# A change to a kernel

A Trainium2 kernel in raw Bass. Each change is traced through the code before it is run; then its result is given, and at the end why.

## The inputs

From the reference program:

~~~python
D_MODEL = 1024
BATCH = 1
SEQ = 512
DEPTH = 2
GLA_HEADS = 4
GLA_DK = D_MODEL // 2 // GLA_HEADS
GLA_DV = D_MODEL // GLA_HEADS
GLA_GATE_RANK = 16
GLA_TAU = 16.0
GLA_CHUNK = 64
SWA_HEADS = 16
SWA_KV_HEADS = 2
SWA_HD = 64
WINDOW = 128
SWA_BLOCK = 128
N_BUCKETS = 32
MAX_DISTANCE = 128
PEER_HEADS = 8
PEER_NKEYS = 128
PEER_NEXPERTS = PEER_NKEYS * PEER_NKEYS
PEER_QDIM = 256
PEER_TOPK = 16
PEER_TOKEN_BLOCK = 128
EPS = 1e-6
GLA_QK_W = GLA_HEADS * GLA_DK
GLA_V_W = GLA_HEADS * GLA_DV
SWA_Q_W = SWA_HEADS * SWA_HD
SWA_KV_W = SWA_KV_HEADS * SWA_HD
SPLIT_SIZES = (GLA_QK_W, GLA_QK_W, GLA_V_W, GLA_GATE_RANK, GLA_V_W, SWA_Q_W, SWA_KV_W, SWA_KV_W, D_MODEL, D_MODEL)
IN_W = GLA_QK_W * 2 + GLA_V_W * 2 + GLA_GATE_RANK + SWA_Q_W + SWA_KV_W * 2 + D_MODEL * 2
kernel_name = 'hybrid_gla_swa_peer_block'
_drawn_inputs = setup_inputs
def setup_inputs(seed: int = 0) -> dict:
    key = jax.random.key(seed)
    ks = jax.random.split(key, 21)
    f32 = jnp.float32
    nrm = lambda k, shape, s: jax.random.normal(k, shape, f32) * s
    L, D = DEPTH, D_MODEL
    return {
        'x': nrm(ks[0], (BATCH, SEQ, D), 1.0),
        'c': nrm(ks[1], (BATCH, D), 1.0),
        'w_ada': nrm(ks[2], (L, D, 6 * D), 0.5 * D ** -0.5),
        'b_ada': nrm(ks[3], (L, 6 * D), 0.02),
        'norm1_g': 1.0 + nrm(ks[4], (L, D), 0.02),
        'w_in': nrm(ks[5], (L, D, IN_W), D ** -0.5),
        'gla_gate_w2': nrm(ks[6], (L, GLA_GATE_RANK, GLA_QK_W), GLA_GATE_RANK ** -0.5),
        'gla_gate_b': nrm(ks[7], (L, GLA_QK_W), 0.1),
        'gla_norm_g': 1.0 + nrm(ks[8], (L, GLA_DV), 0.02),
        'swa_qnorm_g': 1.0 + nrm(ks[9], (L, SWA_HD), 0.02),
        'swa_knorm_g': 1.0 + nrm(ks[10], (L, SWA_HD), 0.02),
        'swa_sinks': nrm(ks[11], (L, SWA_HEADS), 0.5),
        'rel_bias': nrm(ks[12], (N_BUCKETS, SWA_HEADS), 0.2),
        'w_up_a': nrm(ks[13], (L, GLA_V_W, D), GLA_V_W ** -0.5),
        'w_up_b': nrm(ks[14], (L, SWA_Q_W, D), SWA_Q_W ** -0.5),
        'w_out': nrm(ks[15], (L, D, D), D ** -0.5),
        'norm2_g': 1.0 + nrm(ks[16], (L, D), 0.02),
        'peer_wq': nrm(ks[17], (L, D, PEER_HEADS * PEER_QDIM), D ** -0.5),
        'peer_subkeys': nrm(ks[18], (L, 2, PEER_NKEYS, PEER_QDIM // 2), (PEER_QDIM // 2) ** -0.5),
        'peer_u': nrm(ks[19], (L, PEER_NEXPERTS, D), D ** -0.5),
        'peer_v': nrm(ks[20], (L, PEER_NEXPERTS, D), 1.0),
    }
def setup_inputs(seed=0):
    import zlib
    import numpy as np
    out = dict(_drawn_inputs(seed))
    spreads = {}
    factors = {'gla_norm_g': 3.495, 'swa_qnorm_g': 7.51, 'swa_knorm_g': 6.515, 'swa_sinks': 53.692}
    for name, (base, spread) in spreads.items():
        noise = np.random.default_rng([zlib.crc32(name.encode()), seed]).standard_normal(out[name].shape)
        drawn = base * np.exp(spread * noise) if base else spread * noise
        out[name] = __import__('jax').numpy.asarray(drawn.astype(out[name].dtype))
    for name, factor in factors.items():
        out[name] = (out[name] * factor).astype(out[name].dtype)
    return out
~~~

## The kernel

This version passes the check below. Parts that the changes do not touch are left out, as marked.

~~~python
from contextlib import ExitStack
import numpy as np
import concourse.bass as bass
from concourse import mybir
ALU = mybir.AluOpType
ACT = mybir.ActivationFunctionType
F32 = mybir.dt.float32
F32R = mybir.dt.float32r
U32 = mybir.dt.uint32
AX_X = mybir.AxisListType.X
P = 128
DEPTH, SEQ, D = 2, 512, 1024
TT = SEQ // P
KC = D // P
GH, DK, DV, CHUNK = 4, 128, 256, 64
SH, HD = 16, 64
EPS = 1e-6
NEG = -1.0e30
LOWEST = -3.0e38
# ... lines 20 to 26 stand in the diff
U_VE = U_U + NK
N_SPLIT = U_VE + NK
N_ADA1 = 2 * KC
N_ADA2 = N_ADA - N_ADA1
RAW = 4
ORDER_OF = []
for _l in range(DEPTH):
# ... lines 34 to 36 left out
    for _m in range(U_MIXB + 2, U_OUT + 2, 2):
        _o += [("w", _m), ("w", _m + 1)]
        if _l < DEPTH - 1:
            _o += [("a", _m - U_MIXB - 2), ("a", _m - U_MIXB - 1)]
    _o += [("w", m) for m in range(U_OUT + 2, U_WQ + 2)]
# ... lines 42 to 47 stand in the diff
ORDER = {m: n for n, (m, _) in enumerate(COLUMN_UNITS)}
DONE = {}
for _m, _e in COLUMN_UNITS:
    DONE[_m] = (_e, sum(1 for k, e in COLUMN_UNITS if e == _e and k <= _m))
# ... lines 52 to 57 stand in the diff
    i = np.arange(P)
    c[:, C_IDENT:C_IDENT + P] = np.eye(P)
    c[:, C_IOTA:C_IOTA + P] = i[None, :]
    c[:, C_SCAN:C_SCAN + SEQ] = (np.arange(SEQ) % CHUNK != 0)[None, :]
    same = i[:, None] // CHUNK == i[None, :] // CHUNK
# ... lines 63 to 68 stand in the diff
    dist = 255 - np.arange(384)
    return np.broadcast_to(np.where((dist >= 0) & (dist < 128), 0.0, NEG), (P, 384)).astype(np.float32)
def bucket_onehot():
    dist = 255 - np.arange(384)
# ... lines 73 to 80 left out
class Chain:
    def __init__(self, eng, sem):
        self.eng, self.sem, self.n, self.off = eng, sem, 0, 0
    def __call__(self, ins):
        self.n += 1
        ins.then_inc(self.sem, 1)
        self.eng.wait_ge(self.sem, self.off + self.n)
    def enter(self, i, per):
        self.saved, self.per = self.n, per
        self.off, self.n = i * per + self.saved, 0
    def leave(self, count):
        assert self.n == self.per, self.n
        self.off, self.n = 0, self.saved + count * self.per
# ... lines 94 to 101 stand in the diff
    x = at("x", 0, [P, TT, D])
    raw = at("raw", 16, [P, RAW, 1024])
# ... lines 104 to 107 left out
    const = at("const", 80, [P, N_CONST])
    grow = at("grow", 84.5, [P, 2, D])
# ... lines 110 to 113 left out
    Z = 94.875
# ... lines 115 to 147 left out
    part = at("part", Z + 8, [P, 2, SEQ])
# ... lines 149 to 161 left out
    best = at("best", Z + 68, [P, TT, PH, TOPK])
# ... lines 163 to 165 left out
    picked = at("picked", Z + 73, [P, 3, PICKS])
    gden = at("gden", Z + 74.5, [P, 16])
    match = at("match", Z + 76, [P, PH * TOPK, TOPK])
    pair_s = at("pair_s", Z + 84, [P, TT, 2, P])
# ... lines 170 to 187 stand in the diff
    band = at("band", 48, [P, SH, 384])
    ident = const[:, C_IDENT:C_IDENT + P]
    iota = const[:, C_IOTA:C_IOTA + P]
    with ExitStack() as ctx:
        ps = ctx.enter_context(nc.psum_tensor("ps", [P, 8, 512], F32))
        def sem(name):
            return ctx.enter_context(nc.semaphore(name))
        raw_loaded = [sem(f"raw_loaded{b}") for b in range(RAW)]
        ada_used, hi_ready, lo_ready, unit_used = sem("ada_used"), sem("hi_ready"), sem("lo_ready"), sem("unit_used")
        c_loaded, ada_first_loaded = sem("c_loaded"), [sem(f"ada_first_loaded{b}") for b in range(4)]
        col_act, col_dve, row_done = sem("col_act"), sem("col_dve"), sem("row_done")
# ... lines 199 to 207 left out
        x_ready, root_mm, spread_ready = sem("x_ready"), sem("root_mm"), sem("spread_ready")
        gate_mm, soft, decay, decay_exp, keys_ready, tail_mm, tail_ready = (
            sem("gate_mm"), sem("soft"), sem("decay"), sem("decay_exp"),
            sem("keys_ready"), sem("tail_mm"), sem("tail_ready"))
        attn_mm, attn_ready, upd_mm, state_ready, o_mm, o_sq, o_ms, o_rstd, o_done = (
            sem("attn_mm"), sem("attn_ready"), sem("upd_mm"), sem("state_ready"), sem("o_mm"), sem("o_sq"),
            sem("o_ms"), sem("o_rstd"), sem("o_done"))
        tr_mm, tr_hi, tr_done = sem("tr_mm"), sem("tr_hi"), sem("tr_done")
        sq_ready, sq_mm, sq_inv, sq_root, sqk_ready, vs_mm, vs_ready = (
            sem("sq_ready"), sem("sq_mm"), sem("sq_inv"), sem("sq_root"), sem("sqk_ready"), sem("vs_mm"), sem("vs_ready"))
        logit_mm, logit_ready, prob_ready, pT_mm, pT_ready, os_mm, os_ready = (
            sem("logit_mm"), sem("logit_ready"), sem("prob_ready"), sem("pT_mm"), sem("pT_ready"), sem("os_mm"),
            sem("os_ready"))
# ... lines 221 to 239 stand in the diff
        def _(sp):
            def load(place, b):
# ... lines 242 to 260 stand in the diff
            sp.dma_start(mask_s[:], mask_in).then_inc(consts_loaded, 16)
            sp.dma_start(const[:], const_in).then_inc(consts_loaded, 16)
            sp.dma_start(cols[:], cols_in).then_inc(consts_loaded, 16)
            sp.dma_start(x[:], x_in).then_inc(x_loaded, 16)
            for n in range(N_ADA1):
                if n == 12:
                    for h in range(SH):
# ... lines 268 to 275 stand in the diff
                sp.dma_start(rows[:], rows_in[l]).then_inc(params_loaded, 16)
                load_listed(l, 0, RAW)
                if l == 0:
                    sp.wait_ge(band_stored, 16 * SH)
                sp.dma_start(w2[:], w2_in[l]).then_inc(w2_loaded, 16)
# ... lines 281 to 290 left out
                for h in range(SH - 4):
                    load_listed(l, at_head, at_head + 3)
                    at_head += 3
                    sp.wait_ge(bias_free, l * 13 + h + 2)
                    load_bias(h + 4)
                queries = PLACE[l]["w", U_WQ + RAW] - START[l]
                load_listed(l, at_head, queries)
# ... lines 298 to 341 stand in the diff
            sp.wait_ge(out_stored, 16 * TT)
        @block.scalar
        def _(act):
            step = Chain(act, act_step)
            def copy(o, i):
                return act.activation(o, i, ACT.Copy)
            def split_at(l, m, r, s, b):
                act.wait_ge(raw_loaded[b], (r + 1) * 16)
# ... lines 350 to 357 stand in the diff
                act.wait_ge(unit_used, used(l, m))
# ... lines 359 to 365 left out
                elif m in (U_V + 3, U_V + 7):
                    dh = (m - U_V) // 4
                    copy(v_g[:, :, dh * 512:dh * 512 + 512], ps[:, 4:8, :]).then_inc(row_done, 1)
                elif m in (U_R + 3, U_R + 7):
                    dh = (m - U_R) // 4
# ... lines 371 to 425 left out
            def transposed_hi(dst, count):
                for c in range(KC):
                    act.wait_ge(tr_mm, count + c + 1)
# ... lines 429 to 435 stand in the diff
            for l in range(DEPTH):
# ... lines 437 to 521 left out
                for m in range(U_WQ, U_U):
                    n = m - U_WQ
                    act.wait_ge(unit_used, used(l, m))
# ... lines 525 to 527 left out
                    copy(q_hi[:, n % 2, :], ps[:, ORDER[m] % 2, :]).then_inc(qhi_ready, 1)
# ... lines 529 to 545 stand in the diff
                for tt in range(TT):
                    def gate_exp(b):
                        if b == 1:
# ... lines 549 to 596 stand in the diff
                s = b % 2 if s is None else s
# ... lines 598 to 626 stand in the diff
                o = ps[0:width, bank, :]
                for c in range(KC):
# ... lines 629 to 633 left out
                    mm = pe.matmul(o, w_hi[:, s, w], mov_lo[:, c, :], start=False, stop=c == KC - 1)
                mm.then_inc(unit_used, 1)
            def row_unit(q, bank0, s, sta_hi, sta_lo):
                for kk in range(2):
                    w = slice(kk * 512, kk * 512 + 512)
                    for tt in range(TT):
                        t = slice(tt * P, tt * P + P)
                        first, last = q == 0 and kk == 0, q == 3 and kk == 1
                        o = ps[:, bank0 + tt, :]
                        pe.matmul(o, sta_hi[:, 2 * q + kk, t], w_hi[:, s, w], start=first, stop=False)
                        pe.matmul(o, sta_hi[:, 2 * q + kk, t], w_lo[:, s, w], start=False, stop=False)
# ... lines 645 to 651 stand in the diff
                    if eng == "act":
                        pe.wait_ge(col_act, l * ACT_DONE + count)
# ... lines 654 to 656 left out
            def unit(l, m):
                if m in ORDER:
# ... lines 659 to 668 left out
                            ready = dict(arriving=tr_done, before=l * 2 * KC + KC)
# ... lines 670 to 676 stand in the diff
            def norm(k):
                for c in range(KC):
# ... lines 679 to 682 left out
                    for tt in range(TT):
                        mm = pe.transpose(ps[:, 4 + c % 4, tt * P:(tt + 1) * P], xn[:, tt, c * P:(c + 1) * P], ident)
                    mm.then_inc(xT_mm, 1)
            def transposed(src, count):
                for c in range(KC):
                    if c >= 4:
                        pe.wait_ge(tr_done, count + c - 3)
                    for tt in range(TT):
# ... lines 691 to 697 stand in the diff
                    pe.wait_ge(band_out, h - 1)
                pe.matmul(ps[:, h % 2, 0:384], rel[:, h:h + 1].to_broadcast([32, P]), onehot[:], start=True, stop=True
                          ).then_inc(band_mm, 1)
            for l in range(DEPTH):
# ... lines 702 to 704 left out
                pe.wait_ge(w2_loaded, (l + 1) * 16)
                pe.wait_ge(col_act, l * ACT_DONE + DONE[U_LR][1])
                def gate(h):
# ... lines 708 to 807 left out
                def values(h):
# ... lines 809 to 812 left out
                    for b in range(TT):
# ... lines 814 to 816 left out
                        mm = pe.matmul(o, pT[:, h % 2, 2 * b + 1, :], v_s[:, b, kv], start=b == 0, stop=True)
# ... lines 818 to 833 left out
                for m in range(U_MIXB + 1, U_OUT):
                    unit(l, m)
                    if m == U_MIXB + 1:
                        pe.wait_ge(diag_ready, l + 1)
                        for j in range(16):
                            mm = pe.matmul(ps[:, 4 + j // 4, j % 4 * P:j % 4 * P + P], const[:, C_ONES:C_ONES + P],
                                           diag[:, j, :], start=True, stop=True)
# ... lines 841 to 847 stand in the diff
                        pe.wait_ge(row_dve, l + 1)
                    row_unit(q, 4, m % 2, h_hi, h_lo)
                norm(2 * l + 1)
                def score(n):
# ... lines 852 to 857 left out
                    for tt in range(TT):
# ... lines 859 to 862 left out
                        mm = pe.matmul(o, q_lo[:, n % 2, t], sub_hi[:, k], start=False, stop=True)
                    mm.then_inc(score_mm, 1)
# ... lines 865 to 868 left out
                score(15)
# ... lines 870 to 921 stand in the diff
            tt_op = dve.tensor_tensor
            def settle(ins):
                step(ins)
                dve.sem_inc(fence, 1)
            def norm(k, before_scale=None):
# ... lines 927 to 936 left out
                for c in range(0, KC + 2, 2):
                    if c < KC:
# ... lines 939 to 941 left out
                        dve.tensor_scalar(hf[:, c % 4, :], ps[:, 4 + c % 4, :], mod[:, scale0 + c:scale0 + c + 1],
                                          mod[:, shift0 + c:shift0 + c + 1], ALU.mult, ALU.add).then_inc(hf_ready, 1)
# ... lines 944 to 946 left out
            def norm_lo(k, c):
                dve.wait_ge(hhi_ready, k * KC + c + 1)
                tt_op(h_lo[:, c, :], hf[:, c % 4, :], h_hi[:, c, :].bitcast(F32), ALU.subtract).then_inc(h_ready, 1)
            def transposed_lo(dst, hi, count):
# ... lines 951 to 957 stand in the diff
                tt_op(band[:, h, :], ps[:, h % 2, 0:384], mask_s[:], ALU.add).then_inc(band_out, 1)
            def modulation_unit(w, row, n):
# ... lines 960 to 966 stand in the diff
                dve.wait_ge(silu_ready, 1)
                for n in range(N_ADA1):
# ... lines 969 to 1000 left out
            for l in range(DEPTH):
# ... lines 1002 to 1174 left out
                with dve.Fori(0, PH) as i:
# ... lines 1176 to 1178 left out
                    for tt in range(TT):
                        ins = tt_op(cand[:, tt, :].rearrange("p (a b) -> p a b", a=TOPK),
                                    s1[:, tt, :].unsqueeze(2).to_broadcast([P, TOPK, TOPK]),
                                    s2[:, tt, :].unsqueeze(1).to_broadcast([P, TOPK, TOPK]), ALU.add)
                    settle(ins)
                    top16(lambda j: cand[:, j, :], lambda j: rest[:, j, :], lambda j: pair_t[:, j, 0, :],
                          lambda j: pair_i[:, j, 0, :], TT)
# ... lines 1186 to 1196 stand in the diff
                        if b == 0:
# ... lines 1198 to 1205 stand in the diff
                            if side == 0:
                                step(dve.tensor_scalar(half_i[:], src, 4, None, ALU.logical_shift_right))
# ... lines 1208 to 1210 left out
                            step(tt_op(match[:], iota16, half_f[:].unsqueeze(2).to_broadcast([P, PICKS, TOPK]),
                                       ALU.is_equal))
# ... lines 1213 to 1293 stand in the diff
_INS = ["stream", "x", "c", "cols", "rows", "w2", "sub", "rel", "onehot", "mask", "const"]
def lay_out(x, c, w_ada, b_ada, norm1_g, w_in, gla_gate_w2, gla_gate_b, gla_norm_g, swa_qnorm_g, swa_knorm_g,
# ... lines 1296 to 1305 left out
    stream = np.empty((N_ADA1 + START[DEPTH], P, 1024), f)
# ... lines 1307 to 1309 left out
    row = np.empty((DEPTH, P, DV + SH), f)
    at = np.cumsum([0, 512, 512, 1024, 16, 1024, 1024, 128, 128, 1024, 1024])
# ... lines 1312 to 1316 left out
        for gate, up in ((ga, w_up_a[l]), (gb, w_up_b[l])):
            units.append(np.stack([columns(gate), columns(up)], 1).reshape(2 * KC, P, 1024))
        units += [rows(w_out[l]), columns(peer_wq[l])]
        split = np.concatenate(units)
        for (kind, k), place in PLACE[l].items():
# ... lines 1322 to 1331 left out
        row[l] = np.concatenate([gla_norm_g[l], swa_sinks[l]])[None, :]
# ... lines 1333 to 1352 left out
~~~

## The check

Each version is built for the chip and then run in the instruction-level simulator with its race detector on. The run must end, and the outputs must be finite and agree with the reference within bounds. A version can fail by a data race, a semaphore race, a deadlock, NaN or inf, wrong values, a read of memory that it has not written, or a refusal by the build. The simulator fills memory that was never written with NaN and refuses most reads of bytes that still belong to an earlier tile.

## Change 1, to the kernel above

~~~diff
--- before.py
+++ after.py
@@ -20,7 +20,7 @@
 GLA_TAU = 16.0
 PH, NK, TOPK = 8, 128, 16
 PICKS = PH * TOPK
-GT = 64
+VB = 6
 N_ADA = 6 * KC
 U_Q, U_K, U_LR, U_V, U_R, U_SQ, U_SK, U_SV, U_MIXA, U_MIXB = 0, 4, 8, 9, 17, 25, 33, 35, 36, 52
 U_OUT, U_WQ, U_U = 68, 76, 92
@@ -42,6 +42,7 @@
     ORDER_OF.append(_o + [("w", m) for m in range(U_WQ + 2, N_SPLIT)])
 START = [sum(len(o) for o in ORDER_OF[:_l]) for _l in range(DEPTH + 1)]
 PLACE = [{u: START[_l] + p for p, u in enumerate(ORDER_OF[_l])} for _l in range(DEPTH)]
+SLOT = [{u: p - NK * _l for u, p in PLACE[_l].items()} for _l in range(DEPTH)]
 COLUMN_UNITS = ([(m, "act") for m in range(U_Q, U_V)] + [(m, "act") for m in range(U_SQ, U_MIXA)]
                 + [(m, "act" if m % 2 == 0 else "dve") for m in range(U_MIXA, U_OUT)]
                 + [(m, "dve") for m in range(U_WQ, U_U)] + [(m, "act") for m in range(U_U, U_VE)])
@@ -52,6 +53,7 @@
 ACT_DONE = sum(1 for _, e in COLUMN_UNITS if e == "act")
 DVE_DONE = sum(1 for _, e in COLUMN_UNITS if e == "dve")
 C_IDENT, C_IOTA, C_SCAN, C_CAUSAL, C_HEADS, C_ONES, N_CONST = 0, 128, 256, 768, 896, 1024, 1152
+C_TOKEN = C_HEADS + 64
 V_N1, V_N2, V_BADA, V_GB, V_QN, V_KN, N_COLS = 0, 8, 16, 64, 68, 69, 70
 def constants():
     c = np.zeros((P, N_CONST), np.float32)
@@ -63,6 +65,7 @@
     c[:, C_CAUSAL:C_CAUSAL + P] = same & (i[:, None] <= i[None, :])
     c[:, C_HEADS + 18] = (i < HD) / HD
     c[:, C_HEADS + 19] = (i >= HD) / HD
+    c[:, C_TOKEN:C_TOKEN + TT] = i[:, None] + P * np.arange(TT)[None, :]
     c[:, C_ONES:C_ONES + P] = 1.0
     return c
 def band_mask():
@@ -94,8 +97,9 @@
 def trunk(nc, stream, x_in, c_in, cols_in, rows_in, w2_in, sub_in, rel_in, onehot_in, mask_in, const_in,
           out):
     band_d = nc.dram_tensor("band_bias", (SH, P * 384), F32, kind="Internal").ap()
-    act_d = nc.dram_tensor("expert_act", (NK, P, SEQ), F32, kind="Internal").ap()
-    gate_d = nc.dram_tensor("expert_gate", (SEQ // GT, P, NK, GT), F32, kind="Internal").ap()
+    act_d = nc.dram_tensor("expert_act", (NK * P * SEQ, 1), F32, kind="Internal").ap()
+    act_units = act_d.rearrange("(i j t) o -> i j (t o)", i=NK, j=P)
+    down_d = [nc.dram_tensor(f"expert_down{l}", (NK * P, D), F32, kind="Internal").ap() for l in range(DEPTH)]
     base = (nc.sbuf_base + 31) // 32 * 32
     def at(name, kb, shape, dt=F32):
         return nc.alloc_sbuf_tensor_at(name, shape, dt, offset=base + int(kb * 1024))
@@ -170,18 +174,13 @@
     pair_t = at("pair_t", Z + 88, [P, TT, 2, TOPK])
     pair_i = at("pair_i", Z + 88.5, [P, TT, 2, TOPK], U32)
     pair_r = at("pair_r", Z + 89, [P, TT, 2, P])
-    g_round = at("g_round", Z + 14, [P, TT, P], F32R)
-    idxT = at("idxT", Z + 100, [P, TT, 4, P])
-    gatebuf = at("gatebuf", Z + 36, [P, 2, NK, GT])
-    hot_j = at("hot_j", Z + 0, [P, 2, 4, P], F32R)
-    hot_i = at("hot_i", Z + 4, [P, 2, 4, 2, P], F32R)
-    pick = at("pick", Z + 12, [P, 4, P])
-    same_i = at("same_i", Z + 108, [P, 2, 4, P])
-    y = at("y", Z + 0, [P, TT, D])
-    g_hi = at("g_hi", Z + 16, [P, 2, 8, SEQ], F32R)
-    g_lo = at("g_lo", Z + 48, [P, 2, 8, SEQ], F32R)
-    a_in = at("a_in", Z + 80, [P, 4, 2, SEQ])
-    g_in = at("g_in", Z + 96, [P, 4, SEQ // GT, 2, GT])
+    e_act = at("e_act", Z + 100, [P, TT, PICKS], U32)
+    e_row = at("e_row", Z + 102, [P, TT, PICKS], U32)
+    gate = at("gate", Z + 104, [P, TT, PICKS])
+    acts = at("acts", Z + 106, [P, TT, PICKS])
+    e_id = at("e_id", Z + 75, [P, PICKS])
+    down = [at(f"down{b}", Z + 4 * b, [P, D]) for b in range(VB)]
+    y = at("y", Z + 24, [P, 2, D])
     rel = at("rel", Z + 96, [32, SH])
     onehot = at("onehot", Z + 96.5, [32, 384])
     mask_s = at("mask_s", Z + 98, [P, 384])
@@ -221,19 +220,17 @@
         mixed_sum, mixed_hi, mixed_ready, row_dve = sem("mixed_sum"), sem("mixed_hi"), sem("mixed_ready"), sem("row_dve")
         sub_loaded, subhi_ready, sub_ready, qhi_ready, score_mm, score_ready = (
             sem("sub_loaded"), sem("subhi_ready"), sem("sub_ready"), sem("qhi_ready"), sem("score_mm"), sem("score_ready"))
-        gexp_in, gexp, picked_ready, pick_mm, ghi_ready, idx_ready = (
-            sem("gexp_in"), sem("gexp"), sem("picked_ready"), sem("pick_mm"), sem("ghi_ready"), sem("idx_ready"))
-        hot_ready, hot_used, gate_ready, gate_stored = (sem("hot_ready"), sem("hot_used"), sem("gate_ready"),
-                                                        [sem("gate_stored0"), sem("gate_stored1")])
+        gexp_in, gexp, index_ready, gate_ready = sem("gexp_in"), sem("gexp"), sem("index_ready"), sem("gate_ready")
         gel_stored = [sem("gel_stored0"), sem("gel_stored1")]
-        ag_loaded, w_prod, w_hi_ready, w_ready = ([sem(f"ag_loaded{b}") for b in range(4)], sem("w_prod"),
-                                                  sem("w_hi_ready"), sem("w_ready"))
-        y_done, out_ready, out_stored = sem("y_done"), sem("out_ready"), sem("out_stored")
+        down_stored, down_used = sem("down_stored"), sem("down_used")
+        acts_got = [sem(f"acts_got{tt}") for tt in range(TT)]
+        down_got = [sem(f"down_got{b}") for b in range(VB)]
+        out_ready, out_stored = sem("out_ready"), sem("out_stored")
         act_step, dve_step, fence = sem("act_step"), sem("dve_step"), sem("fence")
-        y_zero, same_ready, w2_loaded = sem("y_zero"), sem("same_ready"), sem("w2_loaded")
+        w2_loaded = sem("w2_loaded")
         block = ctx.enter_context(nc.Block())
         def used(l, m):
-            return l * N_SPLIT + m + 3
+            return l * U_VE + m + 3
         def ada_count(l, n):
             return N_ADA1 + l * N_ADA + (n - N_ADA1 if n >= N_ADA1 else N_ADA2 + n) + 1
         @block.sync
@@ -242,19 +239,27 @@
                 sp.dma_start(raw[:, b, :], stream[bass.ds(place, 1)].rearrange("o p f -> p (o f)")
                              ).then_inc(raw_loaded[b], 16)
             def load_split(l, m, b):
-                sp.wait_ge(lo_ready, m + (l * N_SPLIT - RAW + 1))
+                sp.wait_ge(lo_ready, m + (l * U_VE - RAW + 1))
                 load(m + (PLACE[l]["w", 0 + U_U] - U_U + N_ADA1), b)
             def load_listed(l, first, last):
                 for p in range(first, last):
-                    place = START[l] + p
-                    if place >= RAW:
-                        l0 = l if p >= RAW else l - 1
-                        kind, k = ORDER_OF[l0][p - RAW]
+                    n = SLOT[l][ORDER_OF[l][p]]
+                    if n >= RAW:
+                        l0, p0 = (l, p - RAW) if p >= RAW else (l - 1, len(ORDER_OF[l - 1]) - NK + p - RAW)
+                        kind, k = ORDER_OF[l0][p0]
                         if kind == "w":
-                            sp.wait_ge(lo_ready, l0 * N_SPLIT + k + 1)
+                            sp.wait_ge(lo_ready, l0 * U_VE + k + 1)
                         else:
                             sp.wait_ge(ada_used, ada_count(l0, k))
-                    load(N_ADA1 + place, place % RAW)
+                    load(N_ADA1 + START[l] + p, n % RAW)
+                    if p >= RAW and 0 <= p - RAW < NK:
+                        copy_down(l, p - RAW)
+            def copy_down(l, n):
+                unit = stream[N_ADA1 + PLACE[l]["w", U_VE] + n].rearrange("p (k c) -> p k c", k=2)
+                g, dh, q = n // 8, n // 4 % 2, n % 4
+                e = g * 1024 + q * 256
+                sp.dma_start(down_d[l][e:e + 256, dh * 512:dh * 512 + 512].rearrange("(k p) c -> p k c", k=2), unit
+                             ).then_inc(down_stored, 16)
             sp.dma_start(silu_first[:], c_in).then_inc(c_loaded, 16)
             sp.dma_start(rel[:], rel_in).then_inc(consts_loaded, 16)
             sp.dma_start(onehot[:], onehot_in).then_inc(consts_loaded, 16)
@@ -268,8 +273,6 @@
                         sp.wait_ge(band_out, h + 1)
                         sp.dma_start(band_d[h].rearrange("(p c) -> p c", p=P), band[:, h, :]).then_inc(band_stored, 16)
                 sp.dma_start(ada_first[:, n, :], stream[n]).then_inc(ada_first_loaded[n // 4], 16)
-            for half in range(2):
-                sp.sem_inc(gate_stored[half], 16)
             for l in range(DEPTH):
                 if l:
                     sp.wait_ge(small_free, l)
@@ -298,44 +301,13 @@
                 sp.wait_ge(h_ready, (2 * l + 2) * KC)
                 sp.dma_start(sub_raw[:], sub_in[l]).then_inc(sub_loaded, 16)
                 load_listed(l, queries, queries + RAW)
+                for n in range(queries, NK):
+                    copy_down(l, n)
                 with sp.Fori(U_WQ // RAW + 2, U_VE // RAW - 2) as i:
                     for b in range(RAW):
                         load_split(l, i * RAW + b, b)
-                def load_pair(pair, b):
-                    src = bass.ds(pair * 2, 2)
-                    sp.dma_start(a_in[:, b], act_d[src].rearrange("i j t -> j i t")).then_inc(ag_loaded[b], 16)
-                    sp.dma_start(g_in[:, b].rearrange("p c i t -> p c (i t)"),
-                                 gate_d[:, :, src].rearrange("c j i t -> j c (i t)")).then_inc(ag_loaded[b], 16)
-                v0 = U_VE
-                for n in range(v0 - 8, v0 - 4):
+                for n in range(U_VE - 8, U_VE):
                     load_split(l, n, n % RAW)
-                for half in range(2):
-                    sp.wait_ge(gate_stored[half], 16 + (l + 1) * TT * 16)
-                sp.wait_ge(y_zero, l + 1)
-                sp.wait_ge(gel_stored[0], 16 * (l * (NK // 2) + 8) + 16)
-                sp.wait_ge(gel_stored[1], 16 * (l * (NK // 2) + 8) + 16)
-                for b in range(4):
-                    load_pair(b, b)
-                    load_split(l, v0 - 4 + b, b)
-                for b in range(RAW):
-                    load_split(l, v0 + b, b)
-                for s in range(2):
-                    sp.wait_ge(gel_stored[s], 16 + (l + 1) * (NK // 2) * 16)
-                for b in range(4):
-                    sp.wait_ge(w_ready, l * (NK // 2) + b + 1)
-                    load_pair(4 + b, b)
-                for b in range(RAW):
-                    load_split(l, v0 + RAW + b, b)
-                with sp.Fori(1, NK // 8 - 1) as g:
-                    for k in range(2):
-                        for b in range(RAW):
-                            load_split(l, g * 8 + (v0 + k * RAW + b), b)
-                        for b in (2 * k, 2 * k + 1):
-                            sp.wait_ge(w_ready, g * 4 + (l * (NK // 2) + b + 1))
-                            load_pair(g * 4 + (4 + b), b)
-                for k in range(2):
-                    for b in range(RAW):
-                        load_split(l, N_SPLIT - 8 + k * RAW + b, b)
             for tt in range(TT):
                 sp.wait_ge(out_ready, tt + 1)
                 sp.dma_start(out[tt * P:(tt + 1) * P, :], x[:, tt, :]).then_inc(out_stored, 16)
@@ -350,8 +322,8 @@
                 act.wait_ge(unit_used, used(l, m) - 2)
                 copy(w_hi[:, s, :], raw[:, b, :]).then_inc(hi_ready, 1)
             def split_next(l, m):
-                place = PLACE[l]["w", m]
-                split_at(l, m, place // RAW, m % 2, place % RAW)
+                n = SLOT[l]["w", m]
+                split_at(l, m, n // RAW, m % 2, n % RAW)
             def column_out(l, m, dst, func=ACT.Copy):
                 act.activation(dst, ps[0:dst.shape[0], ORDER[m] % 2, :], func).then_inc(col_act, 1)
             def after_unit(l, m):
@@ -429,7 +401,6 @@
                     copy(dst[:, c, :], ps[:, 4 + c % 4, :]).then_inc(tr_hi, 1)
             act.sem_inc(gel_stored[0], 16)
             act.sem_inc(gel_stored[1], 16)
-            act.sem_inc(gate_ready, 2)
             act.wait_ge(consts_loaded, 80)
             act.wait_ge(c_loaded, 16)
             act.activation(silu_first[:], silu_first[:], ACT.Silu).then_inc(silu_ready, 1)
@@ -529,17 +500,19 @@
                     if n:
                         keep_scores(n - 1)
                 keep_scores(15)
-                def experts(i, n, first, extra=None):
+                def experts(i, n, first, extra=None, ahead=4):
                     for b in range(4):
                         mm = i * n + (U_U + first + b)
                         act.wait_ge(unit_used, used(l, mm))
-                        split_at(l, mm + 2, i * (n // RAW) + (PLACE[l]["w", U_U] + first + b + 2) // RAW, b % 2, (b + 2) % RAW)
+                        if b < ahead:
+                            split_at(l, mm + 2, i * (n // RAW) + (SLOT[l]["w", U_U] + first + b + 2) // RAW, b % 2,
+                                     (b + 2) % RAW)
                         act.wait_ge(gel_stored[b % 2], i * (n * 8) + 16 * (l * NK + first + b - b % 2) // 2 + 16)
                         act.activation(gel[:, b % 2, :], ps[:, b % 2, :], ACT.Gelu_apprx_tanh).then_inc(col_act, 1)
                         if extra:
                             extra(b)
                         act.wait_ge(col_act, i * n + (l * ACT_DONE + DONE[U_U][1] + first + b))
-                        act.dma_start(act_d[bass.ds(i * n + (first + b), 1)].rearrange("o j t -> j (o t)"),
+                        act.dma_start(act_units[bass.ds(i * n + (first + b), 1)].rearrange("o j t -> j (o t)"),
                                       gel[:, b % 2, :]).then_inc(gel_stored[b % 2], 16)
                 with act.Fori(0, 9) as i:
                     experts(i, 4, 0)
@@ -549,48 +522,9 @@
                             act.wait_ge(gexp_in, l * TT + tt + 1)
                             act.activation(best[:, tt], best[:, tt], ACT.Exp).then_inc(gexp, 1)
                     experts(0, 4, 36 + 4 * tt, gate_exp)
-                    act.wait_ge(pick_mm, l * TT + tt + 1)
-                    copy(idxT[:, tt, 0:2, :], ps[:, 4, 0:256].rearrange("p (a b) -> p a b", a=2))
-                    copy(g_round[:, tt, :], ps[:, 4, 256:384]).then_inc(ghi_ready, 1)
-                with act.Fori(0, TT) as tt:
-                    def gates(k):
-                        def extra(b):
-                            for g in range(2):
-                                n = (k * 4 + b) * 2 + g
-                                half = n // 16
-                                act.wait_ge(hot_used, tt * 32 + (l * P + n + 1 + 2))
-                                if n % 16 == 0:
-                                    act.wait_ge(gate_stored[half], tt * 16 + (l * TT * 16 + 16))
-                                t = 4 * (n % 16)
-                                copy(gatebuf[:, half, :, t:t + 4],
-                                     ps[:, 4 + n % 2, :].rearrange("p (t i) -> p i t", t=4)).then_inc(gate_ready, 1)
-                                if n % 16 == 15:
-                                    act.wait_ge(gate_ready, tt * 32 + (l * P + n + 1 + 2))
-                                    act.dma_start(gate_d[bass.ds(tt * 2 + half, 1)].rearrange("o j i t -> j (o i t)"),
-                                                  gatebuf[:, half].rearrange("p i t -> p (i t)")
-                                                  ).then_inc(gate_stored[half], 16)
-                        return extra
-                    for k in range(4):
-                        experts(tt, 16, 52 + 4 * k, gates(k))
-                def pair_hi(g, kk, s):
-                    act.wait_ge(w_prod, g * 4 + (l * 64 + kk + 1))
-                    copy(g_hi[:, s, 2 * kk:2 * kk + 2, :], a_in[:, kk]).then_inc(w_hi_ready, 1)
-                def sum_group(g, s, last=False):
-                    for u in range(8):
-                        act.wait_ge(unit_used, g * 8 + used(l, U_VE + u))
-                        if not (last and u > 5):
-                            split_at(l, g * 8 + (U_VE + u + 2), g * 2 + (PLACE[l]["w", U_VE] + u + 2) // RAW, u % 2,
-                                     (u + 2) % RAW)
-                        if u % 2 and not last:
-                            pair_hi(g + 1, u // 2, 1 - s)
-                experts(0, 4, 116)
-                experts(0, 4, 120)
-                experts(0, 4, 124, lambda b: pair_hi(0, b, 0))
-                with act.Fori(0, 7) as i:
-                    sum_group(i * 2, 0)
-                    sum_group(i * 2 + 1, 1)
-                sum_group(14, 0)
-                sum_group(15, 1, last=True)
+                with act.Fori(0, 18) as i:
+                    experts(i, 4, 52)
+                experts(0, 4, 124, ahead=2)
         @block.gpsimd
         def _(pool):
             def split(m, b, s=None):
@@ -598,29 +532,34 @@
                 pool.wait_ge(hi_ready, m + 1)
                 pool.tensor_tensor(w_lo[:, s, :], raw[:, b, :], w_hi[:, s, :].bitcast(F32), ALU.subtract
                                    ).then_inc(lo_ready, 1)
-            def product(l, g, b):
-                pool.wait_ge(ag_loaded[b], g * 32 + (l * 512 + 32))
-                a4 = a_in[:, b].rearrange("p i (c t) -> p c i t", t=GT)
-                pool.tensor_tensor(a4, a4, g_in[:, b], ALU.mult).then_inc(w_prod, 1)
+            def fetch_act(l, tt, k):
+                pool.indirect_dma_start(out=acts[:, tt, k:k + 1], out_offset=None, in_=act_d,
+                                        in_offset=bass.IndirectOffsetOnAxis(ap=e_act[:, tt, k:k + 1], axis=0)
+                                        ).then_inc(acts_got[tt], 16)
+            def fetch_down(l, tt, k):
+                n = tt * PICKS + k
+                if n >= VB:
+                    pool.wait_ge(down_used, l * TT * PICKS + n - VB + 1)
+                pool.indirect_dma_start(out=down[n % VB][:], out_offset=None, in_=down_d[l],
+                                        in_offset=bass.IndirectOffsetOnAxis(ap=e_row[:, tt, k:k + 1], axis=0)
+                                        ).then_inc(down_got[n % VB], 16)
             for l in range(DEPTH):
-                v0 = l * N_SPLIT + U_VE
                 for m in range(U_U):
-                    split(l * N_SPLIT + m, PLACE[l]["w", m] % RAW, m % 2)
-                with pool.Fori(U_U // RAW, U_VE // RAW - 1) as i:
+                    split(l * U_VE + m, SLOT[l]["w", m] % RAW, m % 2)
+                with pool.Fori(U_U // RAW, U_VE // RAW) as i:
                     for b in range(RAW):
-                        split(i * RAW + (l * N_SPLIT + b), b)
-                split(v0 - RAW, 0)
-                for b in range(RAW - 1):
-                    split(v0 - RAW + b + 1, b + 1)
-                    product(l, 0, b)
-                product(l, 0, RAW - 1)
-                with pool.Fori(0, 15) as g:
-                    for u in range(8):
-                        split(g * 8 + (v0 + u), u % RAW)
-                        if u % 2:
-                            product(l, g + 1, u // 2)
-                for u in range(8):
-                    split(v0 + 120 + u, u % RAW)
+                        split(i * RAW + (l * U_VE + b), b)
+                pool.wait_ge(index_ready, (l + 1) * TT)
+                for s in range(2):
+                    pool.wait_ge(gel_stored[s], 16 + (l + 1) * (NK // 2) * 16)
+                for k in range(PICKS):
+                    fetch_act(l, 0, k)
+                pool.wait_ge(down_stored, (l + 1) * NK * 16)
+                for tt in range(TT):
+                    for k in range(PICKS):
+                        fetch_down(l, tt, k)
+                        if tt < TT - 1:
+                            fetch_act(l, tt + 1, k)
         @block.tensor
         def _(pe):
             def column_unit(m, bank, s, mov_hi, mov_lo, width=P, arriving=None, before=0):
@@ -645,7 +584,7 @@
                         mm = pe.matmul(o, sta_lo[:, 2 * q + kk, t], w_hi[:, s, w], start=False, stop=last)
                 mm.then_inc(unit_used, 1)
             def column(l, m, mov_hi, mov_lo, width=P, arriving=None, before=0):
-                pe.wait_ge(lo_ready, l * N_SPLIT + m + 1)
+                pe.wait_ge(lo_ready, l * U_VE + m + 1)
                 n = ORDER[m]
                 if n >= 2:
                     eng, count = DONE[COLUMN_UNITS[n - 2][0]]
@@ -670,7 +609,7 @@
                     column(l, m, *mov, width=16 if m == U_LR else P, **ready)
                 else:
                     j, q = (m - U_V) // 4, (m - U_V) % 4
-                    pe.wait_ge(lo_ready, l * N_SPLIT + m + 1)
+                    pe.wait_ge(lo_ready, l * U_VE + m + 1)
                     if q == 0 and j:
                         pe.wait_ge(row_done, l * 4 + j)
                     row_unit(q, 4, m % 2, h_hi, h_lo)
@@ -691,7 +630,6 @@
                         mm = pe.transpose(ps[:, 4 + c % 4, tt * P:(tt + 1) * P], src[:, tt, c * P:(c + 1) * P], ident)
                     mm.then_inc(tr_mm, 1)
             pe.sem_inc(unit_used, 2)
-            pe.sem_inc(hot_used, 2)
             pe.wait_ge(consts_loaded, 80)
             for h in range(SH):
                 if h >= 2:
@@ -841,7 +779,7 @@
                         mm.then_inc(grow_mm, 1)
                 for m in range(U_OUT, U_WQ):
                     q, j = (m - U_OUT) % 4, (m - U_OUT) // 4
-                    pe.wait_ge(lo_ready, l * N_SPLIT + m + 1)
+                    pe.wait_ge(lo_ready, l * U_VE + m + 1)
                     if j == 0:
                         pe.wait_ge(mixed_ready, l * KC + 2 * q + 2)
                     elif q == 0:
@@ -870,52 +808,14 @@
                 def experts(i, n, first, extra=None):
                     for b in range(4):
                         e = i * n + (first + b)
-                        pe.wait_ge(lo_ready, e + (l * N_SPLIT + U_U + 1))
+                        pe.wait_ge(lo_ready, e + (l * U_VE + U_U + 1))
                         pe.wait_ge(col_act, e + (l * ACT_DONE + DONE[U_U][1] - 2))
                         column_unit(None, b % 2, b % 2, h_hi, h_lo)
                         if extra:
                             extra(b)
-                with pe.Fori(0, 9) as i:
+                with pe.Fori(0, 32) as i:
                     experts(i, 4, 0)
-                for tt in range(TT):
-                    experts(0, 4, 36 + 4 * tt)
-                    pe.wait_ge(picked_ready, l * TT + tt + 1)
-                    if tt:
-                        pe.wait_ge(idx_ready, l * TT + tt)
-                    for r in range(3):
-                        mm = pe.transpose(ps[:, 4, r * P:(r + 1) * P], picked[:, r, :], ident)
-                    mm.then_inc(pick_mm, 1)
-                pe.wait_ge(idx_ready, (l + 1) * TT)
-                with pe.Fori(0, TT) as tt:
-                    def gates(k):
-                        def extra(b):
-                            for g in range(2):
-                                n = (k * 4 + b) * 2 + g
-                                pe.wait_ge(hot_ready, tt * 32 + (l * P + n + 1))
-                                pe.wait_ge(gate_ready, tt * 32 + (l * P + n + 1))
-                                for q in range(4):
-                                    o = ps[:, 4 + n % 2, q * P:(q + 1) * P]
-                                    pe.matmul(o, hot_j[:, n % 2, q, :], hot_i[:, n % 2, q, 0, :], start=True, stop=False)
-                                    mm = pe.matmul(o, hot_j[:, n % 2, q, :], hot_i[:, n % 2, q, 1, :], start=False,
-                                                   stop=True)
-                                mm.then_inc(hot_used, 1)
-                        return extra
-                    for k in range(4):
-                        experts(tt, 16, 52 + 4 * k, gates(k))
-                for k in range(3):
-                    experts(0, 4, 116 + 4 * k)
                 pe.wait_ge(col_act, (l + 1) * ACT_DONE)
-                def sum_group(g, s):
-                    for u in range(8):
-                        if u < 4:
-                            pe.wait_ge(w_ready, g * 4 + (l * 64 + u + 1))
-                        pe.wait_ge(lo_ready, g * 8 + (l * N_SPLIT + U_VE + u + 1))
-                        if u % 4 == 0:
-                            pe.wait_ge(y_done, g * 2 + (l * 32 + u // 4 + 1))
-                        row_unit(u % 4, u // 4 * 4, u % 2, g_hi[:, s], g_lo[:, s])
-                with pe.Fori(0, 8) as i:
-                    sum_group(i * 2, 0)
-                    sum_group(i * 2 + 1, 1)
         @block.vector
         def _(dve):
             step = Chain(dve, dve_step)
@@ -951,7 +851,6 @@
                 for c in range(KC):
                     dve.wait_ge(tr_hi, count + c + 1)
                     tt_op(dst[:, c, :], ps[:, 4 + c % 4, :], hi[:, c, :].bitcast(F32), ALU.subtract).then_inc(tr_done, 1)
-            dve.sem_inc(y_done, 2)
             dve.wait_ge(consts_loaded, 80)
             for h in range(SH):
                 dve.wait_ge(band_mm, h + 1)
@@ -960,7 +859,7 @@
                 dve.tensor_tensor_reduce(w, w, row[:], 1.0, 0.0, ALU.mult, ALU.add, accum_out=mod[:, n:n + 1]
                                          ).then_inc(ada_used, 1)
             def streamed_modulation(l, n):
-                place = PLACE[l]["a", n]
+                place = SLOT[l]["a", n]
                 dve.wait_ge(raw_loaded[place % RAW], 16 * (place // RAW + 1))
                 modulation_unit(raw[:, place % RAW, :], silu_row, n)
             def first_modulation():
@@ -1186,11 +1085,6 @@
                     dve.tensor_copy(best[:, :, bass.ds(i, 1), :], pair_t[:, :, 0:1, :])
                     step(dve.tensor_copy(posi[:, :, bass.ds(i, 1), :], pair_i[:, :, 0:1, :]))
                     step.leave(PH)
-                def pick_rows(tt):
-                    dve.wait_ge(ghi_ready, l * TT + tt + 1)
-                    dve.tensor_copy(idxT[:, tt, 2, :], g_round[:, tt, :].bitcast(F32))
-                    tt_op(idxT[:, tt, 3, :], ps[:, 4, 256:384], g_round[:, tt, :].bitcast(F32), ALU.subtract
-                          ).then_inc(idx_ready, 1)
                 iota16 = const[:, C_IOTA:C_IOTA + TOPK].unsqueeze(1).to_broadcast([P, PICKS, TOPK])
                 for tt in range(TT):
                     for b in range(4):
@@ -1198,8 +1092,6 @@
                             step(dve.tensor_copy(gden[:, 8:16], best[:, tt, :, 0]))
                             tt_op(best[:, tt], best[:, tt], gden[:, 8:16].unsqueeze(2).to_broadcast([P, PH, TOPK]),
                                   ALU.subtract).then_inc(gexp_in, 1)
-                            if tt:
-                                pick_rows(tt - 1)
                         elif b < 3:
                             side = b - 1
                             src = posi[:, tt].rearrange("p h k -> p (h k)")
@@ -1213,81 +1105,48 @@
                             m4 = match[:].rearrange("p (h k) a -> p h k a", h=PH)
                             t4 = topf[:, tt].rearrange("p (h s) a -> p h s a", s=2)[:, :, side, :]
                             step(tt_op(m4, m4, t4.unsqueeze(2).to_broadcast([P, PH, TOPK, TOPK]), ALU.mult))
-                            if tt and side == 0:
-                                dve.wait_ge(pick_mm, l * TT + tt)
                             step(dve.tensor_reduce(picked[:, side, :], match[:], AX_X, ALU.add))
                         else:
+                            step(dve.scalar_tensor_tensor(out=e_id[:], in0=picked[:, 0, :], scalar=float(NK),
+                                                          in1=picked[:, 1, :], op0=ALU.mult, op1=ALU.add))
+                            dve.tensor_copy(e_row[:, tt, :], e_id[:])
+                            step(dve.tensor_scalar(e_act[:, tt, :], e_id[:], float(SEQ),
+                                                   const[:, C_TOKEN + tt:C_TOKEN + tt + 1], ALU.mult, ALU.add))
+                            dve.sem_inc(index_ready, 1)
                             dve.wait_ge(gexp, l * TT + tt + 1)
-                            if tt:
-                                dve.wait_ge(picked_ready, l * TT + tt)
                             step(dve.tensor_reduce(gden[:, 0:8], best[:, tt], AX_X, ALU.add))
                             step(dve.reciprocal(gden[:, 0:8], gden[:, 0:8]))
-                            tt_op(picked[:, 2, :].rearrange("p (h k) -> p h k", h=PH), best[:, tt],
-                                  gden[:, 0:8].unsqueeze(2).to_broadcast([P, PH, TOPK]), ALU.mult
-                                  ).then_inc(picked_ready, 1)
-                pick_rows(TT - 1)
-                dve.wait_ge(idx_ready, (l + 1) * TT)
-                iota4 = iota.unsqueeze(1).to_broadcast([P, 4, P])
-                with dve.Fori(0, TT) as tt:
-                    step.enter(tt, 1)
-                    step(dve.tensor_copy(pick[:], idxT[:, bass.ds(tt, 1)].rearrange("p o a b -> p (o a) b")))
-                    def row(n, r):
-                        return pick[:, r, 4 * n:4 * n + 4].unsqueeze(2).to_broadcast([P, 4, P])
-                    def match_i(n):
-                        tt_op(same_i[:, n % 2], iota4, row(n, 0), ALU.is_equal).then_inc(same_ready, 1)
-                    match_i(0)
-                    for n in range(32):
-                        dve.wait_ge(hot_used, tt * 32 + (l * P + n + 1))
-                        tt_op(hot_j[:, n % 2], iota4, row(n, 1), ALU.is_equal)
-                        if n < 31:
-                            if n:
-                                dve.wait_ge(hot_ready, tt * 32 + (l * P + n))
-                            match_i(n + 1)
-                        dve.wait_ge(same_ready, tt * 32 + (l * P + n + 1))
-                        tt_op(hot_i[:, n % 2, :, 0, :], same_i[:, n % 2], row(n, 2), ALU.mult)
-                        tt_op(hot_i[:, n % 2, :, 1, :], same_i[:, n % 2], row(n, 3), ALU.mult).then_inc(hot_ready, 1)
-                    dve.wait_ge(hot_ready, tt * 32 + (l * P + 32))
-                step.leave(TT)
-                dve.wait_ge(hot_used, (l + 1) * P + 2)
-                dve.memset(y[:], 0.0).then_inc(y_zero, 1)
-                dve.wait_ge(y_zero, l + 1)
-                def pair_lo(g, kk, s):
-                    dve.wait_ge(w_hi_ready, g * 4 + (l * 64 + kk + 1))
-                    tt_op(g_lo[:, s, 2 * kk:2 * kk + 2, :], a_in[:, kk], g_hi[:, s, 2 * kk:2 * kk + 2, :].bitcast(F32),
-                          ALU.subtract).then_inc(w_ready, 1)
-                def add_sums(g, dh):
-                    dve.wait_ge(unit_used, g * 8 + (used(l, U_VE) + 4 * dh + 3))
-                    dve.wait_ge(y_done, g * 2 + (l * 32 + dh + 1))
-                    w = slice(dh * 512, dh * 512 + 512)
-                    tt_op(y[:, :, w], y[:, :, w], ps[:, 4 * dh:4 * dh + 4, :], ALU.add).then_inc(y_done, 1)
-                def sum_group(g, s, first=False, last=False):
-                    for u in range(8):
-                        if u == 0 and not first:
-                            add_sums(g - 1, 1)
-                        if u == 4:
-                            add_sums(g, 0)
-                            if last:
-                                dve.wait_ge(y_done, (l + 1) * 32 + 1)
-                                step(tt_op(y[:, :, 0:512], y[:, :, 0:512],
-                                           grow[:, 1, 0:512].unsqueeze(1).to_broadcast([P, TT, 512]), ALU.mult))
-                                step(tt_op(x[:, :, 0:512], x[:, :, 0:512], y[:, :, 0:512], ALU.add))
-                        if u % 2 and not last:
-                            pair_lo(g + 1, u // 2, 1 - s)
-                for kk in range(4):
-                    pair_lo(0, kk, 0)
-                sum_group(0, 0, first=True)
-                sum_group(1, 1)
-                with dve.Fori(1, 7) as i:
-                    sum_group(i * 2, 0)
-                    sum_group(i * 2 + 1, 1)
-                sum_group(14, 0)
-                sum_group(15, 1, last=True)
-                add_sums(15, 1)
-                dve.wait_ge(y_done, (l + 1) * 32 + 2)
+                            step(tt_op(gate[:, tt, :].rearrange("p (h k) -> p h k", h=PH), best[:, tt],
+                                       gden[:, 0:8].unsqueeze(2).to_broadcast([P, PH, TOPK]), ALU.mult))
+                def landed(l, n):
+                    return l * len(range(n % VB, TT * PICKS, VB)) + n // VB + 1
+                def total(tt, part):
+                    return ps[:, 4 + 2 * part:6 + 2 * part, :].rearrange("p a b -> p (a b)") if tt < 2 else y[:, part, :]
+                dve.wait_ge(col_act, (l + 1) * ACT_DONE)
                 for tt in range(TT):
-                    step(tt_op(y[:, tt, 512:], y[:, tt, 512:], grow[:, 1, 512:], ALU.mult))
-                    tt_op(x[:, tt, 512:], x[:, tt, 512:], y[:, tt, 512:], ALU.add
-                          ).then_inc(x_ready if l < DEPTH - 1 else out_ready, 1)
+                    n0 = l * TT * PICKS + tt * PICKS
+                    dve.wait_ge(acts_got[tt], 16 * (l + 1) * PICKS)
+                    step(tt_op(gate[:, tt, :], gate[:, tt, :], acts[:, tt, :], ALU.mult))
+                    for k in range(PICKS):
+                        b = (tt * PICKS + k) % VB
+                        row, w = down[b][:], gate[:, tt, k:k + 1]
+                        dve.wait_ge(down_got[b], 16 * landed(l, tt * PICKS + k))
+                        o = total(tt, k % 2)
+                        if k < 2:
+                            dve.tensor_scalar(o, row, w, None, ALU.mult).then_inc(down_used, 1)
+                        else:
+                            dve.wait_ge(down_used, n0 + k - 1)
+                            dve.scalar_tensor_tensor(out=o, in0=row, scalar=w, in1=o, op0=ALU.mult, op1=ALU.add
+                                                     ).then_inc(down_used, 1)
+                    dve.wait_ge(down_used, n0 + PICKS)
+                    if tt < 2:
+                        step(dve.tensor_copy(y[:, 0, :], total(tt, 0)))
+                        step(tt_op(y[:, 0, :], y[:, 0, :], total(tt, 1), ALU.add))
+                    else:
+                        step(tt_op(y[:, 0, :], y[:, 0, :], y[:, 1, :], ALU.add))
+                    step(tt_op(y[:, 0, :], y[:, 0, :], grow[:, 1, :], ALU.mult))
+                    step(tt_op(x[:, tt, :], x[:, tt, :], y[:, 0, :], ALU.add))
+                    dve.sem_inc(x_ready if l < DEPTH - 1 else out_ready, 1)
                 if l < DEPTH - 1:
                     dve.wait_ge(x_ready, (2 * l + 2) * TT)
                     dve.sem_inc(small_free, 1)
~~~

### Trace

1. Hunks in order.
 - Constants: GT goes, VB=6 arrives, SLOT[l][u] = PLACE − 128·l, C_TOKEN=960 with four token columns.
 - DRAM: act_d becomes (NK·P·SEQ, 1) with view act_units; gate_d goes; down_d[l] of (16384, 1024) arrives.
 - SBUF: e_act, e_row, gate, acts at Z+100..108, e_id at Z+75, down[0..5] at Z+0..24, y at Z+24..32.
 - Semaphores: index_ready, down_stored, down_used, acts_got[4], down_got[6] replace the hot, pick, ag and w families. used() now counts U_VE per layer.
 - SP: the ring skips value units and copy_down copies them DRAM to DRAM.
 - ACT: experts are retimed, with gate and sum work gone.
 - Pool: 220 splits per layer, then gathers.
 - PE: 32 trips of four experts, no transposes, no sums.
 - DVE: indices, gates, weighted row sums in PSUM banks 4-7 or in y.

2. Ring arithmetic. U_U=92, U_VE=220, N_SPLIT=348. Does layer 1 find the right slot? Layer 0 sends all but its 128 value units through raw, so layer 1's position p is load START[1]+p−128, which is SLOT. For p=0..3 in layer 1, p0 = len−128+p−4 names unit 216+p, and SP waits lo_ready ≥ 217+p. Pool makes exactly 220 lo_ready increments in layer 0, so this is the right release. 128 is a multiple of 4, so slot parity against m is what PLACE gave.

3. SP load coverage. load_listed ends at unit U_WQ+7=83. Fori(21, 53) loads 84..211, and range(212, 220) loads the rest. The wait for m is lo_ready ≥ m+220l−3, the split of m−4. Pool splits 0..91, then Fori(23, 55) does 92..219. Counts agree.

4. ACT splits. Fori(0,9) handles experts 0..35, four tt groups 36..51, Fori(0,18) 52..123, then 124..127 with ahead=2. Expert b splits mm+2; the final two splits are 218 and 219. Is a next-layer split missing or doubled? The old ending also stopped at its last unit, with u>5 excluded, so layer-start splits remain where they were. For layer 1 unit 0 the hi wait is used(1,0)−2 = 221 = 2 + 219 uses, which means unit 218, the last user of that half, is done. This closes.

5. copy_down. Unit n has g=n//8, dh=n//4%2, q=n%4. The old sum_group ran u with q=u%4 and banks u//4·4, contracting w's half kk with expert block g·8+2q+kk. The destination row is g·1024+q·256+k·128+p and the columns dh·512; these agree. n=0: rows 0..255, columns 0..511. n=127: g=15, dh=1, q=3, rows 16128..16383. Coverage: p−RAW runs up to queries−1 bounded by 128, and range(queries, NK) does the remainder, so 128 copies add 2048 provided the left-out load_listed calls are contiguous. Could layer 1 copies satisfy layer 0's wait of 2048? SP waits small_free ≥ 1 first, which DVE raises after consuming every layer 0 gather, hence after Pool passed that wait. Ordered.

6. Index values. e_id = picked0·128 + picked1, at most 16383. e_act = e_id·512 + token, with token = i+128·tt ≤ 511, at most 8388607, below 2^24, so fp32 is exact before the U32 write. act_units flat index is (i·128+j)·512+t, the same. C_TOKEN 960..963 lies under C_ONES at 1024. Could a window over C_HEADS reach it? The marked columns 18 and 19 suggest a short sliding window, but the reading lines are left out; nothing printed reaches column 960.

7. Index publication. e_row is written by an unstepped tensor_copy, then e_act is stepped, then index_ready rises. Does Pool see e_row? VectorE's queue is strict FIFO by the Trainium skill's PSUM page, and the awaited completion belongs to the later instruction on that queue. The four waits (l+1)·4 cover all tt. e_id is rewritten for the next tt only after the stepped e_act. picked is rewritten after steps as well, and its PE reader is gone, so dropping the pick_mm wait loses nothing.

8. Gather order. Before the first fetch_act Pool waits index_ready and both gel_stored at 16+(l+1)·1024: 64 stores each plus the initial 16. All act_d bytes are therefore stored. fetch_down adds down_stored. These are full totals; the DMA page of the Trainium skill warns that DMAs in flight on one semaphore can fill each other's partial count.

9. down slots. n=0..5 take no wait; n=6 waits down_used ≥ 1; n=511 waits 506, row 505 consumed, slot 1 both times (511%6=1, 505%6=1). In layer 1 the first six are behind index_ready 8, after DVE finished layer 0. landed: slots 0,1 receive 86 per layer, others 85. For n=511, l=0: 85+1=86, right. Layer 1 n=2: 85+1=86, right. One gather per slot is in flight, so no partial count can fool the wait.

10. Does the interleave lock up? fetch_act(tt+1,k) follows fetch_down(tt,k), which needs only rows six back. DVE for tt=0 needs acts of tt=0, all issued beforehand. tt+1's acts are all issued before tt+1's rows. No cycle.

11. DVE accumulation. Parity k%2 picks the total. k=2 waits n0+1, so k=0 finished; k=127 waits n0+126, so k=125 finished. k=0 and 1 overwrite by tensor_scalar. Reuse across tt: banks 4-7 are read by a stepped copy and a stepped add; y by stepped adds. Legality: scalar_tensor_tensor has SBUF row, SBUF pointer scalar and one PSUM tensor; the final add reads y plus one PSUM operand. All are fp32 PSUM writes. Bank meetings: PE and ACT touch only banks 0/1 in the experts, DVE waits col_act for the whole layer, and PE's next norm depends on DVE.

12. Space and lifetimes. down plus y end at Z+32, acts at Z+108, inside the earlier Z+112. e_id at Z+75..75.5 sits between gden and match at Z+76. Down writes start after all index work, when DVE only makes gates from best and gden at Z+68..75. gel's address is left out, but the old code wrote Z+0..32 while gel was live.

13. Weights: gate times acts, then rows, then grow[:,1], then x; x_ready and out_ready are raised four times per layer after a step. Final values match the old formula, in plain fp32.

14. No fault was met. The riskiest new access is the gather into a reused down slot, closed by `pool.wait_ge(down_used, l * TT * PICKS + n - VB + 1)` and the per-slot down_got. Residual doubt lies in left-out lines and the indirect DMA form. The forecast is a pass.

Verdict before the run: it passes the check (chance of passing: 80 in 100).

### Result

The version passed the check. It also gave the right result on a Trainium2 chip.

## Why change 1 passed

A near version deadlocked:

~~~text
DeadlockException: Deadlock detected!
simulate(): machine quiescent with 37 timeline(s) still parked — deadlock:
  core 0 I-16079: parked on SemWait { wait: SyncWait { sync_type: semaphore, id: 170, ant_name: Some("logit_ready"), wait_mode: sem_ge_imm, wait_value: Some(18), wait_reg: None }, receive_overhead_ns: 29 }
  core 0 I-21307: parked on SemWait { wait: SyncWait { sync_type: semaphore, id: 100, ant_name: Some("raw_loaded0"), wait_mode: sem_ge_imm, wait_value: Some(1760), wait_reg: None }, receive_overhead_ns: 7 }
[cut]
~~~

From that version to this one:

~~~diff
--- before.py
+++ after.py
@@ -860,5 +860,5 @@
                                          ).then_inc(ada_used, 1)
             def streamed_modulation(l, n):
-                place = PLACE[l]["a", n]
+                place = SLOT[l]["a", n]
                 dve.wait_ge(raw_loaded[place % RAW], 16 * (place // RAW + 1))
                 modulation_unit(raw[:, place % RAW, :], silu_row, n)
~~~

The place most easily broken is the raw ring's numbering. SP no longer loads the 128 value units into `raw`; they go DRAM to DRAM. Every consumer of `raw` must therefore count loads without them: `SLOT = [{u: p - NK * _l ...`. SP loads at `n % RAW` with that n, and the DVE modulation reader must wait in the same numbering, which `place = SLOT[l]["a", n]` gives.

The near version kept `PLACE` there. In layer 0 both numbers agree. In layer 1 `PLACE` is 128 too high, so the slot stays right (128 is a multiple of 4) but the wait is 16·32 = 512 too large. The message's `raw_loaded0` at 1760 is 16·110, place 436; SLOT would be 308 and the wait 1248. The parked engine is not named; DVE is likely, because the differing line changes only this wait.

SP, in `load_listed`, reuses that slot only after `sp.wait_ge(ada_used, ada_count(l0, k))`, which the parked modulation would have raised. So `raw_loaded0` cannot climb to 1760 and the ring stops. The `logit_ready` wait is probably a consequence. This rule comes from the code, and the message shows the stop. The place of the layer 1 "a" units stands in left-out lines.

The trace in hindsight. Step 2 decided most of it: the slot arithmetic and release waits are right. But the trace never examined `streamed_modulation`, the line the near version had wrong; step 1 omits that hunk, so this risk passed unexamined.

Step 7, "The four waits (l+1)·4": Pool has one `index_ready` wait per layer, at 4(l+1). Step 13, "x_ready and out_ready are raised four times per layer": the printed end of the layer raises one of them four times, `x_ready` in layer 0 and `out_ready` in layer 1.

Steps 4, 5, 6 and 12 rested partly on left-out lines: layer-start splits, contiguous `load_listed` calls, the C_HEADS window and gel's address. The passing run, and the reported correct chip run, settle these for this version.

To carry over. When some loads are taken out of a shared ring and the ring is renumbered, check every consumer's wait in the second layer, on every engine, against the new count; a skipped number that is a multiple of the ring size leaves the slot right and only the wait wrong.
